# A change to a kernel

A Trainium2 kernel in raw Bass. Each change is traced through the code before it is run; then its result is given, and at the end why.

## The inputs

From the reference program:

~~~python
D_MODEL = 1024
BATCH = 1
SEQ = 512
DEPTH = 1
HEAD_DIM = 64
BRANCH_WIDTH = 8 * HEAD_DIM
RWKV_HEADS = BRANCH_WIDTH // HEAD_DIM
RWKV_WIDTH = BRANCH_WIDTH
RWKV_W_LORA = 64
RWKV_A_LORA = 64
RWKV_G_LORA = 128
RWKV_LN_EPS = 64e-5
NSA_HEADS = BRANCH_WIDTH // HEAD_DIM
NSA_KV_GROUPS = 2
NSA_WIDTH = BRANCH_WIDTH
NSA_KV_WIDTH = NSA_KV_GROUPS * HEAD_DIM
CMP_STRIDE = 16
CMP_LEN = 2 * CMP_STRIDE
CMP_HIDDEN = 256
SEL_BLOCK = 64
SEL_TOPK = 16
SEL_OVERLAP_W = (1.0, 2.0, 2.0, 2.0, 1.0)
SEL_FORCE_SCORE = 1e4
NSA_WINDOW = 512
Q_BLOCK = 128
SWA_HEADS = BRANCH_WIDTH // HEAD_DIM
SWA_KV_HEADS = 2
SWA_WIDTH = BRANCH_WIDTH
SWA_KV_WIDTH = SWA_KV_HEADS * HEAD_DIM
SWA_WINDOW = 128
REL_BUCKETS = 32
REL_MAX_DIST = 1024
FFN_HIDDEN = ((8 * D_MODEL + 3 * 256 - 1) // (3 * 256)) * 256
N_BRANCHES = 3
NORM_EPS = 1e-6
NEG_INF = -1e30
RWKV_COLS = 3 * RWKV_WIDTH + RWKV_W_LORA + RWKV_A_LORA + RWKV_G_LORA
NSA_COLS = NSA_WIDTH + 6 * NSA_KV_WIDTH + 3 * NSA_HEADS
~~~

The reference program's inputs, by name, type and shape:

~~~text
x: float32 [1, 512, 1024]
norm_pre_mix: float32 [1, 1024]
norm_post_mix: float32 [1, 1024]
norm_pre_ffn: float32 [1, 1024]
norm_post_ffn: float32 [1, 1024]
w_in: float32 [1, 1024, 6936]
rwkv_mu: float32 [1, 1792]
rwkv_w0: float32 [1, 512]
rwkv_w2: float32 [1, 64, 512]
rwkv_a0: float32 [1, 512]
rwkv_a2: float32 [1, 64, 512]
rwkv_g2: float32 [1, 128, 512]
rwkv_k_k: float32 [1, 512]
rwkv_k_a: float32 [1, 512]
rwkv_r_k: float32 [1, 8, 64]
rwkv_ln_w: float32 [1, 512]
rwkv_ln_b: float32 [1, 512]
nsa_pe_k: float32 [1, 32, 64]
nsa_pe_v: float32 [1, 32, 64]
nsa_ck_w1: float32 [1, 2048, 256]
nsa_ck_w2: float32 [1, 256, 64]
nsa_cv_w1: float32 [1, 2048, 256]
nsa_cv_w2: float32 [1, 256, 64]
swa_sinks: float32 [1, 8]
rel_bias: float32 [32, 16]
w_branch: float32 [1, 3, 512, 1024]
w_out: float32 [1, 1024, 1024]
ffn_w_gate: float32 [1, 1024, 2816]
ffn_w_up: float32 [1, 1024, 2816]
ffn_w_down: float32 [1, 2816, 1024]
~~~

## The kernel

This version passes the check below. Parts that the changes do not touch are left out, as marked.

~~~python
import numpy as np
import concourse.bass as bass
from concourse import mybir
F32 = mybir.dt.float32
F32R = mybir.dt.float32r
ALU = mybir.AluOpType
ACT = mybir.ActivationFunctionType
AX = mybir.AxisListType
T, D, P = 512, 1024, 128
HD, NH = 64, 8
BW = NH * HD
KC = D // P
# ... lines 13 to 15 left out
FFN = 2816
NF = FFN // P
NCMP = T // 16 - 1
WIN = 128
C = 64
CH = 256
NEG = -1e30
EPS, LN_EPS = 1e-6, 64e-5
BUCKET0 = list(range(16)) + [16, 21, 27, 35, 46, 59, 77, 99, 128, 166, 216, 280, 363, 470]
PAR = {}
# ... lines 26 to 28 left out
    PAR[_name] = _row
# ... lines 30 to 66 left out
JOBS = []
# ... lines 68 to 91 left out
OUT0 = len(JOBS)
for _n in range(KC):
    JOBS.append(("out", _n, 0, 8))
FF0 = len(JOBS)
# ... lines 96 to 98 left out
DN0 = len(JOBS)
DPARTS = [6, 6, 5, 5]
for _d in range(KC):
    for _q in range(4):
        JOBS.append(("down", _d, _q, DPARTS[_q]))
NJ = len(JOBS)
NRAW, NSPL = 4, 2
POOL_HI = [n for n in range(NS0, MERGE0) if not CMP0 <= n < CMP1 + NGG]
# ... lines 107 to 112 stand in the diff
    return sum(not is_cmp(m) for m in range(n))
def width_of(n):
    return 8 if is_cmp(n) else JOBS[n][3]
def loaded_value(n):
    return 16 * sum(LOADS[m] for m in range(n % NRAW, n + 1, NRAW))
# ... lines 118 to 150 left out
    kind, i, j, b = STEPS[step]
# ... lines 152 to 157 left out
def build(nc, x, w_in, w_branch, w_out, w_gate, w_up, w_down, w2, a2, g2, ck1, ck2, cv1, cv2, sinks, rel_bias,
          par1, par2, con, hot, out):
    base = 16512
    class Region:
        def __init__(self, at):
            self.at = at
        def take(self, name, shape, dt=F32):
            n = (4 * int(np.prod(shape[1:])) + 31) // 32 * 32
            t = nc.alloc_sbuf_tensor_at(name, list(shape), dt, offset=self.at)
            self.at += n
            return t
# ... lines 169 to 171 left out
    MISC = per.take("MISC", [P, 96])
    RINV = per.take("RINV", [P, T])
    SQ = per.take("SQ", [P, 2, T])
    SSUM = per.take("SSUM", [P, T])
    WRAW = per.take("WRAW", [P, NRAW, 8, P])
    WHI = per.take("WHI", [P, NSPL, 8, P], F32R)
    WLO = per.take("WLO", [P, NSPL, 8, P], F32R)
    HHI = per.take("HHI", [P, KC, T], F32R)
    HLO = per.take("HLO", [P, KC, T], F32R)
    Z = per.at
    KB = 1024
    def at(name, kb, shape, dt=F32):
        return Region(Z + int(kb * KB)).take(name, shape, dt)
# ... lines 185 to 209 left out
    NQ = at("NQ", 110.5, [P, 10, T])
# ... lines 211 to 218 left out
    TB = at("TB", 74, [P, NH, T])
# ... lines 220 to 235 left out
    MHI = at("MHI", 0, [P, KC, T], F32R)
    MLO = at("MLO", 72, [P, KC, T], F32R)
# ... lines 238 to 251 stand in the diff
    SNK = MISC[:, 0:8]
    EPSC = MISC[:, 8:10]
    PCS = MISC[:, 10:18]
    STAT = MISC[:, 18:42].rearrange("p (a b) -> p a b", b=6)
# ... lines 256 to 261 stand in the diff
        c = CON[name] - NCONP
        return MASK[:, c:c + n]
    def par(name, i):
        return PARC[:, PAR[name] + i:PAR[name] + i + 1]
    bias_rows = nc.dram_tensor("bias_rows", (8, 1024), F32, kind="Internal").ap()
    spilled = nc.dram_tensor("spilled", (len(SPILLED), P, T), F32, kind="Internal").ap()
    def stage(n):
        e = SPILLED.index(n)
        return SQ[:, e % NSTAGE, :]
# ... lines 271 to 276 stand in the diff
    w_loaded = [sem(f"w_loaded{s}") for s in range(NRAW)]
    spill_out = [sem(f"spill_out{e}") for e in range(NSTAGE)]
    swq_in, gates_in = sem("swq_in"), [sem(f"gates_in{s}") for s in range(2)]
    w_hi, w_lo, dense_done, dense_evac = sem("w_hi"), sem("w_lo"), sem("dense_done"), sem("dense_evac")
    prow_T, prow_ok, rel_mm, rel_ok, rel_tbl = sem("prow_T"), sem("prow_ok"), sem("rel_mm"), sem("rel_ok"), sem("rel_tbl")
    rel_in, sc_used = sem("rel_in"), sem("sc_used")
    xT_done, xsq_ok, xlo_ok, xsum_ok = sem("xT_done"), sem("xsq_ok"), sem("xlo_ok"), sem("xsum_ok")
    norm_ss, norm_std, norm_rinv = sem("norm_ss"), sem("norm_std"), sem("norm_rinv")
    mixed_ok, tanh_ok, eps_ok = sem("mixed_ok"), sem("tanh_ok"), sem("eps_ok")
    zmm_done, sig_ok = sem("zmm_done"), sem("sig_ok")
    kk_raw, kk_sq, kk_ss, kk_std, kk_rinv, kk_bc, kk_ok = (sem(s) for s in (
        "kk_raw", "kk_sq", "kk_ss", "kk_std", "kk_rinv", "kk_bc", "kk_ok"))
    selt_in = sem("selt_in")
    cum_ok = sem("cum_ok")
    exp_ok, arbk_ok, ag_mm, bkend_ok, vt_T, vt_ok, bkt_T, bkt_ok = (sem(s) for s in (
        "exp_ok", "arbk_ok", "ag_mm", "bkend_ok", "vt_T", "vt_ok", "bkt_T", "bkt_ok"))
    am_ok, x0_ok, xc0_ok, g_ok, u_mm, ui_ok, xc_mm, xs_mm, xc_ok, xs_ok = (sem(s) for s in (
        "am_ok", "x0_ok", "xc0_ok", "g_ok", "u_mm", "ui_ok", "xc_mm", "xs_mm", "xc_ok", "xs_ok"))
    t1_mm, t1_ok, sa_mm, sa_dve, sa_act, s_mm, ys_mm, y_ok, st_ok = (sem(s) for s in (
        "t1_mm", "t1_ok", "sa_mm", "sa_dve", "sa_act", "s_mm", "ys_mm", "y_ok", "st_ok"))
    gn_mean, gn_c, gn_sq, gn_var, gn_std, gn_bp, gn_bmm, gn_b, gn_rinv, gn_bc, gn_n, gn_aff, gn_ok = (sem(s) for s in (
        "gn_mean", "gn_c", "gn_sq", "gn_var", "gn_std", "gn_bp", "gn_bmm", "gn_b", "gn_rinv", "gn_bc", "gn_n", "gn_aff", "gn_ok"))
    vtok_T, vtok_ok, gl_ok, gl_T, glt_ok = (sem(s) for s in ("vtok_T", "vtok_ok", "gl_ok", "gl_T", "glt_ok"))
    xsplit_ok, cmp_read, hg_u, hg_t, hg_ok, kv_mm, kv_ok = (sem(s) for s in (
        "xsplit_ok", "cmp_read", "hg_u", "hg_t", "hg_ok", "kv_mm", "kv_ok"))
    qk_mm, sc_ok, p_exp, rd_ok, p_ok, snk_ok, p_T, pt_dve, pt_act, pv_mm, o_ev = (sem(s) for s in (
        "qk_mm", "sc_ok", "p_exp", "rd_ok", "p_ok", "snk_ok", "p_T", "pt_dve", "pt_act", "pv_mm", "o_ev"))
# ... lines 304 to 313 stand in the diff
        "dn_sq", "dn_sum", "dn_gain", "dn_T", "tok_act", "fin_ok", "out_stored"))
    def chunked(w, c0, n=P):
# ... lines 316 to 322 stand in the diff
        if kind == "rwkv":
            return [(every, full, chunked(w_in, P * i))]
        if kind == "nsa":
            return [(every, full, chunked(w_in, NSA0 + P * i))]
# ... lines 327 to 330 left out
        if kind == "cmp":
            return [(every, full, chunked((ck1, cv1)[i][part * 4 * P:(part + 1) * 4 * P, :], 0, CH))]
        if kind == "branch" and i % 3 == 0:
            return [(every, full, chunked(w_branch[0], P * (i // 3)))]
        if kind == "branch":
# ... lines 336 to 342 stand in the diff
    def spilled_before(eng, n):
        jobs = [m for m in SPILLED if m < n]
        for s in spill_out:
            mine = [m for m in jobs if spill_sem(m) is s]
            if mine:
# ... lines 348 to 354 stand in the diff
        def do(self, ins):
            self.n += 1
            ins.then_inc(self.sem, 1)
        def link(self, ins):
            self.do(ins)
            self.eng.wait_ge(self.sem, self.n)
        def settle(self):
            self.eng.wait_ge(self.sem, self.n)
    block = nc.Block()
    with block:
        @block.sync
        def _(sp):
            for c in range(2):
                sp.dma_start(XTOK0[:, :, 512 * c:512 * c + 512], x.rearrange("(t p) d -> p t d", p=P)[:, :, 512 * c:512 * c + 512])\
                    .then_inc((x_in, xtok_in)[c], 16)
            for n in range(FF0):
                if n < 2:
                    sp.wait_ge((x_in, xtok_in)[n], 16)
                if n - 4 in SPILLED:
                    sp.wait_ge(dense_evac, group_of(n - 4) + 1)
                    sp.dma_start(spilled[SPILLED.index(n - 4)], stage(n - 4)).then_inc(spill_sem(n - 4), 16)
                if n == ATT_JOB + 3:
                    sp.wait_ge(gn_ok, 4)
                    spilled_before(sp, SW0 + 6)
                    sp.dma_start(SWQ[:, :, :], spilled[0:6].rearrange("b p t -> p b t")).then_inc(swq_in, 16)
                for d in range(GS, KC):
                    if n == MERGE0 + max(1, 3 * (d - 2)):
                        sp.wait_ge(pv_mm, NSA_STEPS)
                        if d >= 5:
                            sp.wait_ge(mt_ok, d - 4)
                        spilled_before(sp, GC0)
                        at0, e0 = 3 * d % 15, 6 + 3 * (d - GS)
                        sp.dma_start(GATES[:, at0:at0 + 3, :], spilled[e0:e0 + 3].rearrange("b p t -> p b t"))\
                            .then_inc(gates_in[(d - GS) % 2], 16)
                if n >= NRAW:
# ... lines 390 to 398 stand in the diff
                    n = FF0 + u
                    sp.wait_ge(w_lo, i * 4 + (n - NRAW + 1))
                    sp.dma_start(WRAW[:, n % NRAW, :, :],
                                 (wg, wu)[u % 2][:, :, bass.ds(i * (2 * P) + P * (u // 2), P)])\
                        .then_inc(w_loaded[n % NRAW], 16)
            wd = w_down.rearrange("(k p) n -> p k n", p=P)
            with sp.Fori(0, KC) as i:
                k0 = 0
                for q in range(4):
                    n = DN0 + q
                    sp.wait_ge(w_lo, i * 4 + (n - NRAW + 1))
                    sp.dma_start(WRAW[:, n % NRAW, 0:DPARTS[q], :],
                                 wd[:, k0:k0 + DPARTS[q], bass.ds(i * P, P)]).then_inc(w_loaded[n % NRAW], 16)
                    k0 += DPARTS[q]
            for n in range(8):
                sp.wait_ge(fin_ok, n + 1)
                cols = slice(512 * (n // 4), 512 * (n // 4) + 512)
                sp.dma_start(out.rearrange("(t p) d -> p t d", p=P)[:, n % 4, cols], OTOK[:, n % 4, cols])\
                    .then_inc(out_stored, 16)
            sp.wait_ge(out_stored, 128)
        @block.gpsimd
        def _(pool):
            pool.memset(TBL[:, :], NEG).then_inc(rel_tbl, 1)
# ... lines 422 to 429 stand in the diff
                if n in POOL_HI:
                    pool.wait_ge(w_loaded[n % NRAW], loaded_value(n))
                    pool.wait_ge(dense_done, n - NSPL + 1)
                    hi_part(n, 0, width_of(n)).then_inc(w_hi, 1)
                pool.wait_ge(w_hi, n + 1)
                lo_part(n, width_of(n)).then_inc(w_lo, 1)
# ... lines 436 to 438 left out
            def split_upto(count):
                while split["at"] < min(count, int(_ends[-1])):
                    n = NS0 + int(np.sum(_ends <= split["at"]))
                    k = 8 - (int(_ends[n - NS0]) - split["at"])
                    if k == 0:
                        pool.wait_ge(w_loaded[n % NRAW], loaded_value(n))
                        pool.wait_ge(dense_done, n - NSPL + 1)
                    hi = hi_part(n, k, k + 2)
# ... lines 447 to 453 left out
                    lo = pool.tensor_tensor(WLO[:, n % NSPL, k:k + 2, :], WRAW[:, n % NRAW, k:k + 2, :],
# ... lines 455 to 486 left out
            split_upto(int(_ends[-1]))
            for n in range(MERGE0, FF0):
# ... lines 489 to 497 stand in the diff
                for u in range(4):
                    pool.wait_ge(w_hi, i * 4 + (FF0 + u + 1))
                    lo_part(FF0 + u, 8).then_inc(w_lo, 1)
            with pool.Fori(0, KC) as i:
                for q in range(4):
                    pool.wait_ge(w_hi, i * 4 + (DN0 + q + 1))
                    lo_part(DN0 + q, DPARTS[q]).then_inc(w_lo, 1)
        @block.scalar
        def _(act):
            act.dma_start(CONP[:, :], con[:, 0:NCONP]).then_inc(con_in, 16)
            act.dma_start(PRAW[0:NPAR1, 0, :], par1).then_inc(par_in, 16)
            act.dma_start(PRAW[0:NPAR2, 1, :], par2).then_inc(par_in, 16)
            act.wait_ge(eps_ok, 1)
            act.activation(MISC[:, 70:72], EPSC, ACT.Square)
# ... lines 512 to 521 stand in the diff
                act.wait_ge(xT_done, k + 1)
                act.activation(HHI[:, k, :], R[k % 4][:, :], ACT.Identity, scale=par("g_pre_mix", k))
                if k >= 2:
                    act.wait_ge(xsum_ok, k - 1)
                act.activation(SQ[:, k % 2, :], R[k % 4][:, :], ACT.Square).then_inc(xsq_ok, 1)
                if k == 3:
# ... lines 528 to 534 left out
                    act.dma_start(SNK, bass.AP(sinks.tensor, 0, [[0, P], [1, NH]])).then_inc(hot_in, 16)
# ... lines 536 to 622 left out
            for m in range(4):
                act.wait_ge(gn_n, m + 1)
                act.activation(TMP[:, m, :], TMP[:, m, :], ACT.Identity, scale=par("ln_w", m),
                               bias=par("ln_b", m)).then_inc(gn_aff, 1)
# ... lines 627 to 637 left out
            def exps(n):
# ... lines 639 to 648 left out
                for g in range(2):
                    act.wait_ge(sc_ok, 2 * n + g + 1)
                    last = act.activation(EB[:, n % 3, g, 0:w], EB[:, n % 3, g, 0:w], ACT.Exp, scale=-1.0,
                                          bias=st[:, g:g + 1], accum_out=st[:, 2 + g:3 + g])
# ... lines 653 to 670 left out
            for b in range(3):
                for m in range(4):
# ... lines 673 to 675 left out
                    act.activation(OHI[:, b, m, :], O[:, b, m, :], ACT.Copy).then_inc(ohi_ok, 1)
            hi_part(MERGE0 + 1)
            act.wait_ge(dense_evac, group_of(MERGE0 - 1) + 1)
            n = MERGE0 + 2
            for d in range(KC):
                if d >= GS:
                    act.wait_ge(gates_in[(d - GS) % 2], 16 * ((d - GS) // 2 + 1))
                for b in range(3):
                    i = 3 * d % 15 + b
                    act.activation(GATES[:, i, :], GATES[:, i, :], ACT.Sigmoid).then_inc(gsig_ok, 1)
                    hi_part(n)
# ... lines 687 to 718 stand in the diff
                act.activation(WHI[:, n % NSPL, 0:chunks, :], WRAW[:, n % NRAW, 0:chunks, :],
                               ACT.Copy).then_inc(w_hi, 1)
            def ffn_act(f, i):
                act.wait_ge(ff_gate, i * 2 + (f + 1))
                act.activation(FT[:, 3 * (f % 2) + 1, :], FT[:, 3 * (f % 2), :], ACT.Sigmoid).then_inc(ff_sig, 1)
# ... lines 724 to 730 stand in the diff
                hi_loop(FF0 + 4, i, 8)
                hi_loop(FF0 + 5, i, 8)
                ffn_act(1, i)
            i = NF // 2 - 1
            hi_loop(FF0 + 2, i, 8)
            hi_loop(FF0 + 3, i, 8)
            ffn_act(0, i)
# ... lines 738 to 750 stand in the diff
                    act.wait_ge(dn_sum, added)
                act.activation(SQ[:, 0, :], DB[b][:, :], ACT.Square).then_inc(dn_sq, 1)
            def token_copy(at0, b, count):
                act.wait_ge(dn_T, count)
                act.activation(OTOK[:, :, at0], R[2 + b][:, :].rearrange("p (t n) -> p t n", t=4), ACT.Copy)                   .then_inc(tok_act, 1)
            def down_act(i, b):
# ... lines 757 to 759 left out
                for q in (2, 3):
                    hi_loop(DN0 + 4 * b + q, i * 2, DPARTS[q])
                token_copy(bass.ds(i * (2 * P) + (b - 1) * P, P), 1 - b, i * 2 + (b + 2))
            down_act(0, 1)
            with act.Fori(1, KC // 2) as i:
# ... lines 765 to 771 stand in the diff
        def _(dve):
            chain = Chain(dve, "dve_chain")
            link, do = chain.link, chain.do
            state = {"evac": 0}
            def evac_rinv(n, dst):
                dve.wait_ge(dense_done, n + 1)
                return dve.tensor_tensor(dst, DB[group_of(n) % 2][:, :], RINV[:, :], ALU.mult)
            def evac(n):
# ... lines 780 to 783 left out
                if kind in ("nsa", "swa") and i < 4:
                    dst = NQ[:, i, :] if kind == "nsa" else stage(n)
                    dve.wait_ge(dense_done, n + 1)
                    ins = dve.scalar_tensor_tensor(out=dst, in0=DB[group_of(n) % 2][:, :], scalar=HD ** -0.5,
# ... lines 788 to 837 left out
            for n in range(NS0):
                cur = PSH[:, n % 2, 1:T + 1]
                dve.wait_ge(dense_done, n + 1)
                ins = dve.tensor_tensor(cur, DB[n % 2][:, :], RINV[:, :], ALU.mult)
# ... lines 842 to 892 left out
            every = lambda name: mask(name, C).unsqueeze(1).broadcast_to([P, NH, C])
# ... lines 894 to 1031 left out
            def bias_of(tiles, h, at0, n, step=1):
                full = tiles[:, h, :]
                return bass.AP(full.tensor, full.offset + at0, [list(full.ap[0]), [-step, n]])
            def scores(n):
# ... lines 1036 to 1039 left out
                if kind == "cmp":
# ... lines 1041 to 1043 left out
                    for g in range(2):
                        full = TB[:, 4 * g, :]
# ... lines 1046 to 1101 left out
            for d in range(KC):
                gates = GATES[:, 3 * d % 15:3 * d % 15 + 3, :]
                for b in range(3):
                    dve.wait_ge(gsig_ok, 3 * d + b + 1)
                    dve.wait_ge(dense_done, n + 1)
                    if b == 0:
                        if d >= 2:
                            dve.wait_ge(mhi_ok, d - 1)
                        ins = dve.tensor_tensor(MT[:, d % 2, :], DB[group_of(n) % 2][:, :], gates[:, 0, :], ALU.mult)
                    else:
                        ins = dve.tensor_tensor(DSH2[:, b - 1, :], DB[group_of(n) % 2][:, :], gates[:, b, :], ALU.mult)
                    ins.then_inc(dense_evac, 1)
                    dve.wait_ge(dense_evac, group_of(n) + 1)
                    if b:
                        ins = dve.tensor_tensor(MT[:, d % 2, :], MT[:, d % 2, :], DSH2[:, b - 1, :], ALU.add)
                        if b == 1:
                            link(ins)
                        else:
                            ins.then_inc(mt_ok, 1)
                    n += 1
# ... lines 1122 to 1163 stand in the diff
                    dve.wait_ge(dense_done, i * 4 + (FF0 + 2 * f + 1))
                    dve.tensor_tensor(FT[:, b, :], DB4[2 * f][:, :], RINV[:, :], ALU.mult).then_inc(ff_gate, 1)
# ... lines 1166 to 1169 left out
                    dve.tensor_tensor(FT[:, b, :], FT[:, b + 1, :], RINV[:, :], ALU.mult).then_inc(ff_x, 1)
                    dve.wait_ge(ff_x, i * 4 + (2 * f + 2))
                    dve.wait_ge(dense_done, i * 4 + (FF0 + 2 * f + 2))
                    dve.tensor_tensor(FT[:, b + 2, :], FT[:, b, :], DB4[2 * f + 1][:, :], ALU.mult).then_inc(ff_hid, 1)
                    dve.wait_ge(ff_hi, i * 2 + (f + 1))
# ... lines 1175 to 1184 stand in the diff
                for b in range(2):
                    dve.wait_ge(dn_sq, i * 2 + (b + 1))
                    dve.tensor_tensor(SSUM[:, :], SSUM[:, :], SQ[:, 0, :], ALU.add).then_inc(dn_sum, 1)
                    dve.wait_ge(dn_T, i * 2 + (b + 1))
# ... lines 1189 to 1201 stand in the diff
        def _(pe):
            dense = {"n": 0, "k": 0}
            def rhs(n, k):
                kind, i, part, _ = JOBS[n]
                if kind == "cmp":
                    kv, c = i, 4 * part + k
# ... lines 1208 to 1215 stand in the diff
                pe.matmul(dst, WHI[:, s, k, :], hi, start=start, stop=False)
                pe.matmul(dst, WHI[:, s, k, :], lo, start=False, stop=False)
                return pe.matmul(dst, WLO[:, s, k, :], hi, start=False, stop=stop)
            def cmp_product(n, k, hi, lo, start, stop):
                dst, cols = R[5][0:2 * NCMP, 0:CH], slice(2 * k, 2 * k + 2)
                whi, wlo = (w[:, n % NSPL, cols, :].rearrange("p k n -> p (k n)") for w in (WHI, WLO))
# ... lines 1222 to 1224 left out
            def steps(count):
                for _ in range(count):
                    n, k = dense["n"], dense["k"]
                    kind, i, part, chunks = JOBS[n]
                    g = group_of(n)
                    if k == 0:
                        pe.wait_ge(w_lo, n + 1)
                        if g >= 2 and kind != "cmp":
                            pe.wait_ge(dense_evac, g - 1)
                        if kind == "cmp":
                            pe.wait_ge(xsplit_ok, i + 1)
                            if i == 1 and part == 0:
                                pe.wait_ge(cmp_read, 1)
                        if kind == "branch":
# ... lines 1239 to 1246 stand in the diff
                    else:
                        last = product(DB[g % 2][:, :], n, k, hi, lo, k == 0, k == chunks - 1)
                    dense["k"] += 1
                    if k == chunks - 1:
                        last.then_inc(dense_done, 1)
                        dense["n"], dense["k"] = n + 1, 0
            def fill(point):
                steps(FILL[point])
            def tr(dst, src, n=P):
                return pe.transpose(dst, src, ident[0:n, 0:n])
# ... lines 1257 to 1259 left out
            tr(R[5][:, 0:NPAR2], PRAW[0:NPAR2, 1, :], NPAR2).then_inc(prow_T, 1)
# ... lines 1261 to 1498 left out
            def pv(n):
                kind, i, j, b = STEPS[n]
                o = group_of_step(n)
                pe.wait_ge(pt_dve, n + 1)
                pe.wait_ge(pt_act, n + 1)
                opens = n == 0 or group_of_step(n - 1) != o
                if opens and o >= 2:
                    pe.wait_ge(o_ev, o - 1)
                bank = R[4 + o % 2]
                if kind == "cmp":
                    for m in range(4):
                        for g in range(2):
                            last = pe.matmul(bank[half[g], m * P:(m + 1) * P], VCZ[:, m, g, :], PTB[:, n % 2, g, 0:P],
                                             start=m == 0, stop=False, skip_group_check=True)
                else:
                    kb = keys_of(n) // P
                    if kind == "swa" and n == NSA_STEPS:
                        pe.wait_ge(vtok_ok, 4)
                    for k in range(kb):
                        for g in range(2):
                            last = pe.matmul(bank[half[g], j * P:(j + 1) * P], VT[:, b, i + 1 - kb + k, half[g]],
                                             PTB[:, n % 2, g, k * P:(k + 1) * P], start=opens and k == 0,
                                             stop=k == kb - 1, skip_group_check=True)
                last.then_inc(pv_mm, 1)
# ... lines 1523 to 1567 stand in the diff
                for f in range(2):
# ... lines 1569 to 1584 stand in the diff
                pe.wait_ge(tok_act, copied)
                for t in range(4):
                    last = tr(R[2 + b][:, t * P:(t + 1) * P], OF[:, b, t * P:(t + 1) * P])
                last.then_inc(dn_T, 1)
            def down_tile(i, b):
                first = isinstance(i, int)
                k0 = 0
                for q in range(4):
                    n = DN0 + 4 * b + q
                    pe.wait_ge(w_lo, i * 8 + (n + 1))
                    if q == 3 and first and b == 0:
                        pe.wait_ge(ff_lo, NF)
                    if q == 0 and not first:
                        pe.wait_ge(dn_gain, i * 2 + (b - 1))
                    for k in range(DPARTS[q]):
                        last = product(DB[b][:, :], n, k, DHI[:, k0 + k, :], DLO[:, k0 + k, :],
                                       k0 + k == 0, k0 + k == NF - 1)
                    last.then_inc(dense_done, 1)
                    k0 += DPARTS[q]
# ... lines 1604 to 1610 stand in the diff
                    down_tile(i, b)
            pe.wait_ge(dn_sum, KC)
            for t in range(4):
                last = pe.matmul(R[0][:, t:t + 1], SSUM[:, t * P:(t + 1) * P], ones[:, 0:1], start=True, stop=True)
            last.then_inc(norm_ss, 1)
# ... lines 1616 to 1641 left out
~~~

## The check

Each version is built for the chip and then run in the instruction-level simulator with its race detector on. The run must end, and the outputs must be finite and agree with the reference within bounds. A version can fail by a data race, a semaphore race, a deadlock, NaN or inf, wrong values, a read of memory that it has not written, or a refusal by the build. The simulator fills memory that was never written with NaN and refuses most reads of bytes that still belong to an earlier tile.

## Change 1, to the kernel above

~~~diff
--- before.py
+++ after.py
@@ -107,6 +107,13 @@
 SPILLED = [n for n in range(SW0, GC0) if JOBS[n][0] != "cmp"]
 NSTAGE = 2
 LOADS = [2 if (j[0] in ("nsa", "swa") and j[1] < 4) or (j[0] == "branch" and j[1] % 3) else 1 for j in JOBS]
+HOME = {OUT0 + 2: NSPL, OUT0 + 3: NSPL + 1, OUT0 + 4: NSPL + 2, OUT0 + 5: NSPL + 3, FF0: NSPL, FF0 + 1: NSPL + 1}
+FREE = {OUT0 + 2: OUT0, OUT0 + 3: OUT0, OUT0 + 4: OUT0, OUT0 + 5: OUT0, OUT0 + 6: OUT0 + 1, OUT0 + 7: OUT0 + 2,
+        FF0: OUT0 + 3, FF0 + 1: OUT0 + 4, FF0 + 2: FF0, FF0 + 3: FF0}
+def slot_of(n):
+    return HOME.get(n, n % NSPL)
+def slot_free(n):
+    return FREE.get(n, n - NSPL + 1)
 def is_cmp(n):
     return JOBS[n][0] == "cmp"
 def group_of(n):
@@ -238,14 +245,16 @@
     MT = at("MT", 122, [P, 2, T])
     DSH2 = at("DSH2", 126, [P, 2, T])
     XTOK = at("XTOK", 24, [P, 4, D])
-    OT = at("OT", 40, [P, KC, T])
-    X1 = at("X1", 116, [P, KC, T])
+    XWHI = at("XWHI", 40, [P, 4, 8, P], F32R)
+    XWLO = at("XWLO", 56, [P, 4, 8, P], F32R)
+    GPM = at("GPM", 16, [P, D])
+    OX = at("OX", 100, [P, 2, D])
+    X1TOK = at("X1TOK", 116, [P, 4, D])
     DHI = at("DHI", 0, [P, NF, T], F32R)
     DLO = at("DLO", 44, [P, NF, T], F32R)
     FT = at("FT", 88, [P, 6, T])
     OF = at("OF", 100, [P, 2, T])
     OTOK = Region(Z - 32 * KB).take("OTOK", [P, 4, D])
-    X1TOK = Region(Z - 16 * KB).take("X1TOK", [P, 4, D])
     HOT = at("HOT", 24, [33, 1024])
     TBL = at("TBL", 28, [33, 16])
     VR = at("VR", 29, [8, 1024])
@@ -256,6 +265,9 @@
     CMAX, CWT = MISC[:, 42:50], MISC[:, 50:58]
     NSNK = MISC[:, 72:80]
     RTOK = MISC[:, 66:70]
+    OSS, OSTD, OBIAS, ORINV, XSS, XRINV = (MISC[:, a:b] for a, b in (
+        (18, 26), (26, 30), (30, 34), (34, 38), (38, 42), (42, 46)))
+    DIAG = SSUM[:, :].rearrange("p (t n) -> p t n", t=4)
     assert Z + 132.9 * KB <= 229344, (Z + 132.9 * KB)
     ident, bones, ones = CONP[:, 0:128], CONP[:, 128:256], CONP[:, 256:384]
     def mask(name, n=128):
@@ -271,6 +283,13 @@
     psum = [nc.alloc_psum_tensor(f"ps{n}", [P, T], F32) for n in range(8)]
     DB, R = psum[0:2], psum[2:8]
     DB4 = [DB[0], DB[1], R[0], R[1]]
+    def out_bank(t, dh):
+        return psum[(2, 3, 4, 5, 0, 1, 6, 7)[4 * dh + t]]
+    def x1_block(h, k):
+        return psum[(2, 3, 0, 1, 2, 3, 4, 6)[4 * h + k // 2]][:, 256 * (k % 2):256 * (k % 2) + 256]
+    def split_of(n):
+        s = slot_of(n)
+        return (WHI[:, s, :, :], WLO[:, s, :, :]) if s < NSPL else (XWHI[:, s - NSPL, :, :], XWLO[:, s - NSPL, :, :])
     sem = lambda name: nc.alloc_semaphore(name)
     con_in, x_in, par_in, wsmall_in, hot_in = sem("con_in"), sem("x_in"), sem("par_in"), sem("wsmall_in"), sem("hot_in")
     tb_in, tbs_in, g2_in, cw2_in, rows_out = sem("tb_in"), sem("tbs_in"), sem("g2_in"), sem("cw2_in"), sem("rows_out")
@@ -304,10 +323,10 @@
     zero_ok, hi_piece = sem("zero_ok"), sem("hi_piece")
     ohi_ok, olo_ok, gsig_ok, mt_ok, mhi_ok, mlo_ok = (sem(s) for s in (
         "ohi_ok", "olo_ok", "gsig_ok", "mt_ok", "mhi_ok", "mlo_ok"))
-    xtok_in, x1T, x1T_ok, out_sq, out_sum = (sem(s) for s in (
-        "xtok_in", "x1T", "x1T_ok", "out_sq", "out_sum"))
-    o_scaled, x1_ok, h2hi_ok, h2lo_ok, x1_sq, x1_ss = (sem(s) for s in (
-        "o_scaled", "x1_ok", "h2hi_ok", "h2lo_ok", "x1_sq", "x1_ss"))
+    xtok_in, gpm_in, out_t, o_sq, o_bias, o_std, ox_ok = (sem(s) for s in (
+        "xtok_in", "gpm_in", "out_t", "o_sq", "o_bias", "o_std", "ox_ok"))
+    x1_ok, x1T, x1_sq, x1_std, h2hi_ok, h2lo_ok, diag_ok = (sem(s) for s in (
+        "x1_ok", "x1T", "x1_sq", "x1_std", "h2hi_ok", "h2lo_ok", "diag_ok"))
     ff_gate, ff_sig, ff_x, ff_hid, ff_hi, ff_lo = (sem(s) for s in (
         "ff_gate", "ff_sig", "ff_x", "ff_hid", "ff_hi", "ff_lo"))
     dn_sq, dn_sum, dn_gain, dn_T, tok_act, fin_ok, out_stored = (sem(s) for s in (
@@ -316,7 +335,7 @@
         return w.rearrange("(k p) n -> p k n", p=P)[:, :, c0:c0 + n]
     def job_sources(n):
         kind, i, part, _ = JOBS[n]
-        every, full = slice(0, P), slice(0, CH if kind == "cmp" else P)
+        every, full = slice(0, P), slice(0, {"cmp": CH, "out": T}.get(kind, P))
         if kind in ("nsa", "swa") and i < 4:
             c = (NSA0 if kind == "nsa" else SWA0) + HD * i
             return [(every, slice(0, HD), chunked(w_in, c, HD)), (every, slice(HD, P), chunked(w_in, c + 4 * HD, HD))]
@@ -336,7 +355,7 @@
             heads = w_branch[i % 3].rearrange("(g j d) n -> g d j n", g=2, d=HD)
             return [(slice(HD * g, HD * g + HD), full, heads[g][:, :, P * (i // 3):P * (i // 3) + P]) for g in range(2)]
         if kind == "out":
-            return [(every, full, chunked(w_out, P * i))]
+            return [(every, full, chunked(w_out, T * (i // 4), T)[:, 2 * (i % 4):2 * (i % 4) + 2, :])]
         raise ValueError(kind)
     def spill_sem(n):
         return spill_out[SPILLED.index(n) % NSTAGE]
@@ -348,7 +367,8 @@
                 eng.wait_ge(s, 16 * len(mine))
     def raw_of(n):
         slot = WRAW[:, n % NRAW, 0:width_of(n), :]
-        return slot.rearrange("p k n -> p (k n)").rearrange("p (k n) -> p k n", n=CH) if is_cmp(n) else slot
+        wide = {"cmp": CH, "out": T}.get(JOBS[n][0])
+        return slot.rearrange("p k n -> p (k n)").rearrange("p (k n) -> p k n", n=wide) if wide else slot
     class Chain:
         def __init__(self, eng, name):
             self.eng, self.sem, self.n = eng, nc.alloc_semaphore(name), 0
@@ -390,9 +410,9 @@
                     sp.wait_ge(w_lo, n - NRAW + 1)
                 for part, cols, src in job_sources(n):
                     sp.dma_start(raw_of(n)[part, :, cols], src).then_inc(w_loaded[n % NRAW], 16)
-                if n == OUT0 + 3:
-                    sp.wait_ge(dense_done, OUT0)
-                    sp.dma_start(XTOK[:, :, :], x.rearrange("(t p) d -> p t d", p=P)).then_inc(xtok_in, 16)
+            sp.wait_ge(dense_done, OUT0)
+            sp.dma_start(XTOK[:, :, :], x.rearrange("(t p) d -> p t d", p=P)).then_inc(xtok_in, 16)
+            sp.dma_start(GPM[:, :], bass.AP(par1.tensor, par1.offset + P * PAR["g_post_mix"], [[0, P], [1, D]])).then_inc(gpm_in, 16)
             wg, wu = (w.rearrange("(k p) n -> p k n", p=P) for w in (w_gate, w_up))
             with sp.Fori(0, NF // 2) as i:
                 for u in range(4):
@@ -422,8 +442,9 @@
             pool.wait_ge(rel_tbl, 1)
             pool.dma_start(TBL[0:32, :], rel_bias).then_inc(rel_in, 16)
             def lo_part(n, chunks):
-                return pool.tensor_tensor(WLO[:, n % NSPL, 0:chunks, :], WRAW[:, n % NRAW, 0:chunks, :],
-                                          WHI[:, n % NSPL, 0:chunks, :].bitcast(F32), ALU.subtract)
+                hi, lo = split_of(n)
+                return pool.tensor_tensor(lo[:, 0:chunks, :], WRAW[:, n % NRAW, 0:chunks, :],
+                                          hi[:, 0:chunks, :].bitcast(F32), ALU.subtract)
             def hi_part(n, k0, k1):
                 return pool.tensor_copy(WHI[:, n % NSPL, k0:k1, :], WRAW[:, n % NRAW, k0:k1, :])
             def whole_tile(n):
@@ -489,9 +510,11 @@
                 whole_tile(n)
             for u in range(4):
                 if u == 2:
-                    for k in range(KC):
-                        pool.wait_ge(o_scaled, k + 1)
-                        pool.tensor_tensor(X1[:, k, :], X1[:, k, :], OT[:, k, :], ALU.add).then_inc(x1_ok, 1)
+                    pool.wait_ge(xtok_in, 32)
+                    for n in range(8):
+                        t, cols = n // 2, slice(T * (n % 2), T * (n % 2) + T)
+                        pool.wait_ge(ox_ok, n + 1)
+                        pool.tensor_tensor(X1TOK[:, t, cols], OX[:, t % 2, cols], XTOK[:, t, cols], ALU.add).then_inc(x1_ok, 1)
                 pool.wait_ge(w_hi, FF0 + u + 1)
                 lo_part(FF0 + u, 8).then_inc(w_lo, 1)
             with pool.Fori(1, NF // 2) as i:
@@ -512,10 +535,10 @@
             def hi_part(n):
                 act.wait_ge(w_loaded[n % NRAW], loaded_value(n))
                 if n >= NSPL:
-                    act.wait_ge(dense_done, n - NSPL + 1)
+                    act.wait_ge(dense_done, slot_free(n))
                 if n in (CMP0, MERGE0):
                     act.wait_ge(w_hi, n)
-                act.activation(WHI[:, n % NSPL, 0:width_of(n), :], WRAW[:, n % NRAW, 0:width_of(n), :],
+                act.activation(split_of(n)[0][:, 0:width_of(n), :], WRAW[:, n % NRAW, 0:width_of(n), :],
                                ACT.Copy).then_inc(w_hi, 1)
             act.wait_ge(prow_ok, 2)
             for k in range(KC):
@@ -687,32 +710,50 @@
                     n += 1
                 act.wait_ge(mt_ok, d + 1)
                 act.activation(MHI[:, d, :], MT[:, d % 2, :], ACT.Copy).then_inc(mhi_ok, 1)
-            for d in range(KC):
-                if n < FF0:
-                    hi_part(n)
-                    n += 1
-                act.wait_ge(dense_evac, group_of(OUT0 + d) + 1)
-                if d >= 2:
-                    act.wait_ge(out_sum, d - 1)
-                act.activation(SQ[:, d % 2, :], OT[:, d, :], ACT.Square).then_inc(out_sq, 1)
-            assert n == FF0
-            def first_hi(m):
-                act.wait_ge(w_loaded[(FF0 + m) % NRAW], loaded_value(FF0 + m))
-                act.wait_ge(dense_done, FF0 + m - NSPL + 1)
-                act.activation(WHI[:, (FF0 + m) % NSPL, :, :], WRAW[:, (FF0 + m) % NRAW, :, :], ACT.Copy).then_inc(w_hi, 1)
-            first_hi(0)
-            act.wait_ge(norm_ss, 2)
-            act.activation(SQ[:, 0, :], R[4][:, :], ACT.Sqrt, scale=1.0 / D, bias=EPSC[:, 0:1]).then_inc(norm_std, 1)
-            first_hi(1)
-            act.wait_ge(norm_rinv, 1)
-            for k in range(KC):
-                act.wait_ge(x1_ok, k + 1)
-                act.activation(HHI[:, k, :], X1[:, k, :], ACT.Identity, scale=par("g_pre_ffn", k)).then_inc(h2hi_ok, 1)
-                if k >= 2:
-                    act.wait_ge(x1_ss, k - 1)
-                act.activation(SQ[:, k % 2, :], X1[:, k, :], ACT.Square).then_inc(x1_sq, 1)
-            act.wait_ge(norm_ss, 3)
-            act.activation(SQ[:, 0, :], R[4][:, :], ACT.Sqrt, scale=1.0 / D, bias=EPSC[:, 0:1]).then_inc(norm_std, 1)
+            assert n == OUT0 + 2
+            for n in range(OUT0 + 2, FF0):
+                hi_part(n)
+            act.wait_ge(dense_done, OUT0 + 4)
+            for t in range(4):
+                if t >= 2:
+                    act.wait_ge(o_sq, t - 1)
+                act.activation(SQ[:, t % 2, :], out_bank(t, 0)[:, :], ACT.Square, accum_out=OSS[:, t:t + 1]).then_inc(o_sq, 1)
+            hi_part(FF0)
+            hi_part(FF0 + 1)
+            def out_stats(t):
+                if t < 3:
+                    act.wait_ge(out_t, t + 1)
+                else:
+                    act.wait_ge(dense_done, FF0)
+                act.wait_ge(o_sq, 3 + t)
+                act.activation(SQ[:, t % 2, :], out_bank(t, 1)[:, :], ACT.Square, accum_out=OSS[:, 4 + t:5 + t]).then_inc(o_sq, 1)
+                act.wait_ge(o_sq, 5 + t)
+                act.wait_ge(o_bias, 1)
+                act.activation(OSTD[:, t:t + 1], OSS[:, 4 + t:5 + t], ACT.Sqrt, scale=1.0 / D,
+                               bias=OBIAS[:, t:t + 1]).then_inc(o_std, 1)
+            def x1_stats(t):
+                act.wait_ge(x1_ok, 2 * t + 2)
+                act.activation(XTOK[:, t, :], X1TOK[:, t, :], ACT.Square,
+                               accum_out=XSS[:, t:t + 1]).then_inc(x1_sq, 1)
+            def h2_high(h):
+                act.wait_ge(x1T, 2 * h + 2)
+                for k in range(KC):
+                    act.activation(HHI[:, k, 256 * h:256 * h + 256], x1_block(h, k), ACT.Identity,
+                                   scale=par("g_pre_ffn", k)).then_inc(h2hi_ok, 1)
+            out_stats(0)
+            out_stats(1)
+            x1_stats(0)
+            out_stats(2)
+            x1_stats(1)
+            h2_high(0)
+            out_stats(3)
+            x1_stats(2)
+            h2_high(1)
+            x1_stats(3)
+            act.wait_ge(x1_sq, 4)
+            act.activation(XRINV, XSS, ACT.Sqrt, scale=1.0 / D, bias=EPSC[:, 0:1]).then_inc(x1_std, 1)
+            hi_part(FF0 + 2)
+            hi_part(FF0 + 3)
             def hi_loop(n, i, chunks):
                 act.wait_ge(w_loaded[n % NRAW], i * 16 + loaded_value(n))
                 act.wait_ge(dense_done, i * 4 + (n - NSPL + 1))
@@ -724,7 +765,11 @@
                 act.wait_ge(ff_hid, i * 2 + (f + 1))
                 act.activation(DHI[:, bass.ds(i * 2 + f, 1), :],
                                FT[:, 3 * (f % 2) + 2, :], ACT.Copy).then_inc(ff_hi, 1)
-            with act.Fori(0, NF // 2 - 1) as i:
+            ffn_act(0, 0)
+            hi_loop(FF0 + 4, 0, 8)
+            hi_loop(FF0 + 5, 0, 8)
+            ffn_act(1, 0)
+            with act.Fori(1, NF // 2 - 1) as i:
                 hi_loop(FF0 + 2, i, 8)
                 hi_loop(FF0 + 3, i, 8)
                 ffn_act(0, i)
@@ -738,13 +783,8 @@
             hi_loop(DN0, 0, DPARTS[0])
             ffn_act(1, i)
             hi_loop(DN0 + 1, 0, DPARTS[1])
-            act.wait_ge(dense_done, DN0)
-            for n in range(0, 8, 2):
-                act.wait_ge(x1T, KC + n + 1)
-                act.activation(X1TOK[:, n // 2, 0:512], R[2 + n % 4][:, :], ACT.Copy).then_inc(tok_act, 1)
             for q in (2, 3):
                 hi_loop(DN0 + q, 0, DPARTS[q])
-            act.wait_ge(norm_rinv, 2)
             def square(b, ended, added):
                 act.wait_ge(dense_done, ended)
                 if added is not None:
@@ -765,7 +805,7 @@
                 for b in range(2):
                     down_act(i, b)
             square(1, NJ, KC - 1)
-            act.wait_ge(norm_ss, 4)
+            act.wait_ge(norm_ss, 3)
             act.activation(RTOK, R[0][:, 0:4], ACT.Sqrt, scale=1.0 / D, bias=EPSC[:, 0:1]).then_inc(norm_std, 1)
             token_copy(slice((KC - 1) * P, KC * P), 1, KC + 2)
         @block.vector
@@ -1122,42 +1162,37 @@
                 dve.wait_ge(mhi_ok, d + 1)
                 dve.tensor_tensor(MLO[:, d, :], MT[:, d % 2, :], MHI[:, d, :].bitcast(F32), ALU.subtract).then_inc(mlo_ok, 1)
             dve.wait_ge(mlo_ok, KC)
-            for d in range(KC):
-                if d == 5:
-                    for k in range(KC):
-                        dve.wait_ge(x1T, k + 1)
-                        dve.tensor_copy(X1[:, k, :], R[k % 4][:, :]).then_inc(x1T_ok, 1)
-                dve.wait_ge(dense_done, n + 1)
-                dve.tensor_copy(OT[:, d, :], DB[group_of(n) % 2][:, :]).then_inc(dense_evac, 1)
-                dve.wait_ge(dense_evac, group_of(n) + 1)
-                n += 1
-                if d == KC - 1:
-                    continue
-                dve.wait_ge(out_sq, d + 1)
-                if d == 0:
-                    dve.tensor_copy(SSUM[:, :], SQ[:, 0, :]).then_inc(out_sum, 1)
-                else:
-                    dve.wait_ge(out_sum, d)
-                    dve.tensor_tensor(SSUM[:, :], SSUM[:, :], SQ[:, d % 2, :], ALU.add).then_inc(out_sum, 1)
-            assert n == FF0
-            dve.wait_ge(norm_std, 2)
-            dve.reciprocal(RINV[:, :], SQ[:, 0, :]).then_inc(norm_rinv, 1)
+            dve.wait_ge(o_sq, 4)
+            dve.tensor_scalar(OBIAS, OSS[:, 0:4], 1.0 / D, EPS, ALU.mult, ALU.add).then_inc(o_bias, 1)
+            dve.wait_ge(gpm_in, 16)
+            def x_out(t):
+                dve.wait_ge(o_std, t + 1)
+                link(dve.reciprocal(ORINV[:, t:t + 1], OSTD[:, t:t + 1]))
+                for dh in range(2):
+                    if t >= 2:
+                        dve.wait_ge(x1_ok, 2 * (t - 2) + dh + 1)
+                    cols = slice(T * dh, T * dh + T)
+                    dve.scalar_tensor_tensor(out=OX[:, t % 2, cols], in0=out_bank(t, dh)[:, :], scalar=ORINV[:, t:t + 1],
+                                             in1=GPM[:, cols], op0=ALU.mult, op1=ALU.mult).then_inc(ox_ok, 1)
+            def h2_low(h):
+                for k in range(KC):
+                    dve.wait_ge(h2hi_ok, 8 * h + 2 * (k // 2) + 2)
+                    cols = slice(256 * h, 256 * h + 256)
+                    dve.scalar_tensor_tensor(out=HLO[:, k, cols], in0=x1_block(h, k), scalar=par("g_pre_ffn", k),
+                                             in1=HHI[:, k, cols].bitcast(F32), op0=ALU.mult, op1=ALU.subtract).then_inc(h2lo_ok, 1)
+            x_out(0)
+            x_out(1)
+            x_out(2)
+            h2_low(0)
+            x_out(3)
+            h2_low(1)
+            dve.wait_ge(x1_std, 1)
+            link(dve.reciprocal(XRINV, XRINV))
+            for t in range(4):
+                dve.tensor_scalar(DIAG[:, t, :], ident, XRINV[:, t:t + 1], None, ALU.mult).then_inc(diag_ok, 1)
+            dve.wait_ge(norm_ss, 2)
+            dve.tensor_copy(RINV[:, :], R[5][:, :]).then_inc(norm_rinv, 1)
             dve.wait_ge(norm_rinv, 1)
-            dve.wait_ge(x1T_ok, KC)
-            def scale_o(k):
-                dve.scalar_tensor_tensor(out=OT[:, k, :], in0=OT[:, k, :], scalar=par("g_post_mix", k), in1=RINV[:, :],
-                                         op0=ALU.mult, op1=ALU.mult).then_inc(o_scaled, 1)
-            scale_o(0)
-            scale_o(1)
-            for k in range(KC):
-                if k + 2 < KC:
-                    scale_o(k + 2)
-                dve.wait_ge(h2hi_ok, k + 1)
-                dve.scalar_tensor_tensor(out=HLO[:, k, :], in0=X1[:, k, :], scalar=par("g_pre_ffn", k),
-                                         in1=HHI[:, k, :].bitcast(F32), op0=ALU.mult, op1=ALU.subtract).then_inc(h2lo_ok, 1)
-            dve.wait_ge(norm_std, 3)
-            dve.reciprocal(RINV[:, :], SQ[:, 0, :]).then_inc(norm_rinv, 1)
-            dve.wait_ge(norm_rinv, 2)
             with dve.Fori(0, NF // 2) as i:
                 for f in range(2):
                     b = 3 * f
@@ -1175,10 +1210,7 @@
                     dve.tensor_tensor(DLO[:, bass.ds(i * 2 + f, 1), :], FT[:, b + 2, :],
                                       DHI[:, bass.ds(i * 2 + f, 1), :].bitcast(F32), ALU.subtract).then_inc(ff_lo, 1)
                     dve.wait_ge(ff_lo, i * 2 + (f + 1))
-            dve.wait_ge(dense_done, DN0)
-            for n in range(1, 8, 2):
-                dve.wait_ge(x1T, KC + n + 1)
-                dve.tensor_copy(X1TOK[:, n // 2, 512:1024], R[2 + n % 4][:, :]).then_inc(x1T_ok, 1)
+            dve.memset(OF[:, 0, 0:1], 0.0).then_inc(tok_act, 4)
             dve.memset(SSUM[:, :], 0.0).then_inc(dn_T, 2)
             dve.wait_ge(dn_T, 2)
             with dve.Fori(0, KC // 2) as i:
@@ -1189,13 +1221,12 @@
                     gain = PARC[:, bass.ds(i * 2 + (PAR["g_post_ffn"] + b), 1)]
                     dve.tensor_tensor(OF[:, b, :], DB[b][:, :], gain.broadcast_to([P, T]), ALU.mult).then_inc(dn_gain, 1)
                     dve.wait_ge(dn_sum, i * 2 + (b + 1))
-            dve.wait_ge(norm_std, 4)
+            dve.wait_ge(norm_std, 2)
             link(dve.reciprocal(RTOK, RTOK))
             for n in range(8):
                 t, cols = n % 4, slice(512 * (n // 4), 512 * (n // 4) + 512)
                 if n % 4 == 0:
                     dve.wait_ge(tok_act, 4 + KC // 2 * (n // 4 + 1))
-                    dve.wait_ge(x1T_ok, KC + 4)
                 dve.scalar_tensor_tensor(out=OTOK[:, t, cols], in0=OTOK[:, t, cols], scalar=RTOK[:, t:t + 1],
                                          in1=X1TOK[:, t, cols], op0=ALU.mult, op1=ALU.add).then_inc(fin_ok, 1)
         @block.tensor
@@ -1208,8 +1239,6 @@
                     return XHI[:, kv, c, :], XLO[:, kv, c, :]
                 if kind == "branch":
                     return OHI[:, i % 3, k, :], OLO[:, i % 3, k, :]
-                if kind == "out":
-                    return MHI[:, k, :], MLO[:, k, :]
                 return HHI[:, k, :], HLO[:, k, :]
             def product(dst, n, k, hi, lo, start, stop):
                 s = n % NSPL
@@ -1239,8 +1268,6 @@
                             pe.wait_ge(olo_ok, 4 * (i % 3) + 4)
                     if n == 0:
                         pe.wait_ge(xlo_ok, k + 1)
-                    if n == OUT0:
-                        pe.wait_ge(mlo_ok, k + 1)
                     hi, lo = rhs(n, k)
                     if kind == "cmp":
                         last = cmp_product(n, k, hi, lo, part == 0 and k == 0, part == 3 and k == 3)
@@ -1523,45 +1550,74 @@
             for n in range(NST + 3):
                 if n < NST:
                     qk(n)
-                if n >= 3:
-                    pv(n - 3)
                 fill(PT_ATT + n)
                 if 2 <= n < NST + 2:
                     p_transpose(n - 2)
+                if n >= 3:
+                    pv(n - 3)
             fill(PT_SPLIT)
             assert dense["n"] == MERGE0
             steps(sum(j[3] for j in JOBS[MERGE0:OUT0]))
-            steps(8 * 5)
-            pe.wait_ge(xtok_in, 32)
-            for k in range(KC):
-                if k >= 4:
-                    pe.wait_ge(x1T_ok, k - 3)
-                for t in range(4):
-                    last = tr(R[k % 4][:, t * P:(t + 1) * P], XTOK[:, t, k * P:(k + 1) * P])
+            def out_product(dst, j, kk, t, start, stop):
+                k, cols = 2 * (j % 4) + kk, slice(t * P, (t + 1) * P)
+                whi, wlo = (w.rearrange("p k n -> p (k n)")[:, T * kk:T * kk + T] for w in split_of(OUT0 + j))
+                pe.matmul(dst, MHI[:, k, cols], whi, start=start, stop=False)
+                pe.matmul(dst, MLO[:, k, cols], whi, start=False, stop=False)
+                return pe.matmul(dst, MHI[:, k, cols], wlo, start=False, stop=stop)
+            def x1_transposes(t):
+                for k in range(KC):
+                    last = tr(x1_block(t // 2, k)[:, P * (t % 2):P * (t % 2) + P], X1TOK[:, t, k * P:(k + 1) * P])
                 last.then_inc(x1T, 1)
-            steps(8 * (KC - 5))
-            pe.wait_ge(out_sum, KC - 1)
-            pe.matmul(R[4][:, :], ones, SSUM[:, :], start=True, stop=False)
-            pe.wait_ge(out_sq, KC)
-            pe.matmul(R[4][:, :], ones, SQ[:, (KC - 1) % 2, :], start=False, stop=True).then_inc(norm_ss, 1)
+            for j in range(4):
+                pe.wait_ge(w_lo, OUT0 + j + 1)
+                for kk in range(2):
+                    pe.wait_ge(mlo_ok, 2 * j + kk + 1)
+                    for t in range(4):
+                        last = out_product(out_bank(t, 0)[:, :], j, kk, t, j == 0 and kk == 0, j == 3 and kk == 1)
+                last.then_inc(dense_done, 1)
+            pe.wait_ge(dense_evac, group_of(OUT0))
+            for t in range(4):
+                for j in range(4, 8):
+                    if t == 0:
+                        pe.wait_ge(w_lo, OUT0 + j + 1)
+                    for kk in range(2):
+                        last = out_product(out_bank(t, 1)[:, :], j, kk, t, j == 4 and kk == 0, j == 7 and kk == 1)
+                    if t == 3 and j == 4:
+                        pe.wait_ge(x1_ok, 4)
+                        x1_transposes(0)
+                        x1_transposes(1)
+                if t < 3:
+                    last.then_inc(out_t, 1)
+                else:
+                    last.then_inc(dense_done, 4)
+            def first_half_tile(u, h):
+                hi, lo = split_of(FF0 + u)
+                cols = slice(256 * h, 256 * h + 256)
+                for k in range(KC):
+                    if u == 0 and h:
+                        pe.wait_ge(h2lo_ok, 8 + k + 1)
+                    pe.matmul(DB4[u][:, cols], hi[:, k, :], HHI[:, k, cols], start=k == 0, stop=False)
+                    pe.matmul(DB4[u][:, cols], hi[:, k, :], HLO[:, k, cols], start=False, stop=False)
+                    last = pe.matmul(DB4[u][:, cols], lo[:, k, :], HHI[:, k, cols], start=False, stop=k == KC - 1)
+                return last
             def ffn_tile(i, f, u):
                 n = FF0 + 2 * f + u
                 pe.wait_ge(w_lo, i * 4 + (n + 1))
                 for k in range(8):
                     last = product(DB4[2 * f + u][:, :], n, k, HHI[:, k, :], HLO[:, k, :], k == 0, k == 7)
                 last.then_inc(dense_done, 1)
-            pe.wait_ge(x1T_ok, KC)
-            pe.wait_ge(dense_evac, group_of(FF0 - 1) + 1)
-            pe.wait_ge(w_lo, FF0 + 1)
-            for k in range(KC):
-                pe.wait_ge(h2lo_ok, k + 1)
-                last = product(DB4[0][:, :], FF0, k, HHI[:, k, :], HLO[:, k, :], k == 0, k == 7)
-                if k == 7:
-                    last.then_inc(dense_done, 1)
-                pe.wait_ge(x1_sq, k + 1)
-                last = pe.matmul(R[4][:, :], ones, SQ[:, k % 2, :], start=k == 0, stop=k == 7)
-                last.then_inc(x1_ss if k < 7 else norm_ss, 1)
-            ffn_tile(0, 0, 1)
+            pe.wait_ge(h2lo_ok, 8)
+            for u in range(2):
+                pe.wait_ge(w_lo, FF0 + u + 1)
+                first_half_tile(u, 0)
+            pe.wait_ge(x1_ok, 6)
+            x1_transposes(2)
+            pe.wait_ge(x1_ok, 8)
+            x1_transposes(3)
+            first_half_tile(0, 1).then_inc(dense_done, 1)
+            first_half_tile(1, 1).then_inc(dense_done, 1)
+            pe.wait_ge(diag_ok, 4)
+            pe.matmul(R[5][:, :], ones, SSUM[:, :], start=True, stop=True).then_inc(norm_ss, 1)
             ffn_tile(0, 1, 0)
             ffn_tile(0, 1, 1)
             with pe.Fori(1, NF // 2) as i:
@@ -1569,16 +1625,6 @@
                     pe.wait_ge(ff_hid, i * 2 + (f - 1))
                     ffn_tile(i, f, 0)
                     ffn_tile(i, f, 1)
-            for n in range(8):
-                if n >= 4:
-                    if n % 2 == 0:
-                        pe.wait_ge(tok_act, (n - 4) // 2 + 1)
-                    else:
-                        pe.wait_ge(x1T_ok, KC + (n - 4) // 2 + 1)
-                for m in range(4):
-                    last = tr(R[2 + n % 4][:, m * P:(m + 1) * P],
-                              X1[:, 4 * (n % 2) + m, (n // 2) * P:(n // 2 + 1) * P])
-                last.then_inc(x1T, 1)
             pe.wait_ge(ff_lo, NF - 1)
             def output_T(b, gained, copied):
                 pe.wait_ge(dn_gain, gained)
@@ -1604,7 +1650,6 @@
                     if q == 2 and not (first and b == 0):
                         output_T(1 - b, i * 2 + b, 4 if first else i * 2 + (b + 2))
             down_tile(0, 0)
-            pe.wait_ge(x1T_ok, KC + 4)
             down_tile(0, 1)
             with pe.Fori(1, KC // 2) as i:
                 for b in range(2):
~~~

### Trace

1. The hunks, in diff order.
 - HOME/FREE add weight slots 2–5 and release counts.
 - The buffer map drops OT and X1. It adds XWHI 40–56 KB, XWLO 56–72, GPM 16–20, OX 100–108 and X1TOK 116–132.
 - MISC columns 18–46 are renamed; DIAG is a view of SSUM.
 - `out_bank`, `x1_block` and `split_of` are new, as are the semaphores `out_t`, `o_sq`, `o_bias`, `o_std`, `ox_ok`, `x1_std`, `diag_ok` and `gpm_in`.
 - `out` jobs load two k-chunks by 512 columns.
 - SP loads XTOK and GPM after the loop. Pool adds x1 in token layout.
 - ACT, DVE and PE get a new output projection, norm and first FFN tile.
 - PE moves `pv(n - 3)` behind `p_transpose(n - 2)`.
 - The tail counts of `norm_ss`, `norm_std` and `norm_rinv` change.

2. Weight slots. OUT0 and OUT0+1 use slots OUT0%2 and the other; OUT0+2..5 use 2..5. OUT0+6 reuses OUT0's slot after `dense_done` OUT0+1, and OUT0+7 after OUT0+2. FF0 reuses slot 2 (OUT0+2's) after OUT0+3, and FF0+1 slot 3 after OUT0+4. FF0+2 and FF0+3 take slots 0/1 after FF0. `lo_part` follows `w_hi`, so it inherits the same release. PE reads OUT and FF0, FF0+1 by `split_of`; `product` uses n%2 for FF0+2 on, which agrees. Every reuse follows its reader.

3. Is the source layout consistent? `raw_of` gives [P,2,512]; the source is chunks 2*(i%4) and the next, columns 512*(i//4). PE takes `T * kk` within the flattened slot and k = 2*(j%4)+kk. For j=5, kk=1: k=3, columns 512–1023. This matches out_bank(t,1).

4. SP order. The OUT0+7 load needs `w_lo` OUT0+4, and that hi needs only `dense_done` OUT0, so SP gets through. XTOK then brings `xtok_in` to 32. The FF0 load waits for `w_lo` FF0-3 = OUT0+5, which frees its raw slot. No cycle. GPM takes eight rows of par1 from `PAR["g_post_mix"]`; the PAR table is left out, so whether that row lies within par1 cannot be confirmed.

5. SBUF overlap. XTOK, GPM and the XW slots are written after `dense_done` OUT0, when PE has ended its OHI/OLO reads. GATES' address is left out; DVE reads it slightly later than that count, so an overlap in 16–72 KB would matter, but none is shown. X1TOK covers MT and DSH2; DVE waits for `mlo_ok` KC before any `ox_ok`, and MT's ACT reads precede `mhi_ok`. OX and OF overlap at 100–104: OF is first written after `x1_std`, which needs all eight Pool adds. DLO[0] at 44 KB lies on FF0+1's weights; it is written after the `ff_hid` that needed `dense_done` FF0+2. DHI covers MHI, GPM and XTOK, all finished by then.

6. PE, first half. Four groups run in psum 2–5, one per bank, each with one start at k=0. `mlo_ok` 2j+kk+1 equals k+1. The banks' attention readers finished, since OLO depends on every pv, which waits for `pt_dve` and `pt_act`. Second-half banks are 0, 1, 6, 7; `dense_evac` ≥ group_of(OUT0) is exactly every earlier evacuation, so DB0 and DB1 are free.

7. Counts. The j loop gives `dense_done` OUT0+1..OUT0+4, and the last product adds 4 to reach FF0. ACT's first squares wait for OUT0+4. The SQ waits in `out_stats` are `o_sq` 3,4,5,6, covering the square two back. Its own result waits are 5..8, correct against 4 + (t+1). DVE's OBIAS waits for 4. SQ's earlier spill DMAs finished before `gates_in`.

8. Could ACT and DVE collide on a bank? `x_out(t)` follows `o_std` t+1, after both squares of token t; ACT's next reads are other banks. `h2_low` waits for 8h+2*(k//2)+2, thus both ACT halves of that bank. Closed by that line; the Trainium skill makes even read with read a collision.

9. Transposes. Tokens 0 and 1 go to psum 2,3,0,1 after `x1_ok` 4, so `x_out` has read those banks. The open token-3 group is in psum 7. Tokens 2 and 3 go to 2,3,4,6: `h2lo_ok` 8 freed 2 and 3, and `x1_ok` 6 freed 4 and 6. Token 3's 5 and 7 stay untouched. First FFN halves use 0 and 1 after `h2lo_ok` 8. The second half's start clears bits over the bank, as the Trainium skill states, but the finished columns 0–255 keep their data.

10. Deadlock around `x1_ok` 4? PE stops in t=3 with `out_t` at 3. ACT runs stats 0 and 1, DVE `x_out` 0 and 1, Pool adds four. Pool's prior lo tiles FF0 and FF0+1 have their hi from ACT before `out_stats`. PE resumes, `x1T` reaches 2, `h2_high(0)` runs, then `out_stats(3)` sees FF0. `x_out(3)` yields `x1_ok` 8, `x1T` 4, `h2_high(1)`, `x1_stats(3)` and `x1_std`. It advances.

11. RINV. ones × DIAG gives XRINV[n,t] at column 128t+n in every partition, which is the FFN token order. R[5] was read by `x_out(3)`, before `x1_std`. x1 itself is O × rinv × gain + x, and HHI/HLO come from x1 × g_pre_ffn; RINV scales afterwards as before. `norm_ss` is 2 here and 3 at the end; `norm_std` 2; `norm_rinv` first reaches 1 here, as the old first wait implies.

12. FFN loop. Iteration 0 is peeled; hi tiles FF0+2 and FF0+3 come from `hi_part`. FF0+4 waits for `dense_done` FF0+3 and FF0+5 for FF0+4. The loop from 1 continues the same sequence. PE's R[0] and R[1] are free, since `h2lo_ok` 16 was waited for.

13. Tail. The memset adds 4 to `tok_act`; ACT's first increment waits for `dn_T` 3, which PE raises only after `tok_act` 4. So no wait is met by two orders. OF's memset precedes the memset whose `dn_T` DVE waits for; VectorE is strict FIFO. X1TOK's removed waits are covered by the `x1_ok` chain.

14. Attention reorder. `pv(n-3)` still waits for `pt_dve` n-2. Transposing step n-2 first would hang only if its probabilities waited for that pv. The copies' two PTB slots need only pv(n-4), issued one trip earlier. The DVE and ACT loops and `p_transpose` are left out, so an evacuation placed ahead of step n-2's probabilities cannot be excluded.

15. Weighing. No printed line yields a fault. The riskiest new access is the transposes into six former output banks, closed by `pe.wait_ge(x1_ok, 4)`, `pe.wait_ge(h2lo_ok, 8)` and `pe.wait_ge(x1_ok, 6)`. The remaining risk is the unseen pv ordering (a hang) and unseen addresses. The forecast is a pass.

Verdict before the run: it passes the check (chance of passing: 77 in 100).

### Result

The version failed with a data race.

~~~text
RaceCondition: Single-core race (core 0)
READ(XWHI_115) without proper synchronization with prior op WRITE(DLO_121) which is DVE instruction #778, but this READ is only synchronized with DVE instructions through #777.
Prior Instruction I-3827 : DVE TensorTensor out=[dt.float32r@DLO_121_set:R[DVE_tmp_3834][[11264, 128], [1, 512]]] in=[dt.float32@FT_122_set+1024:[[3072, 128], [1, 512]], dt.float32@DHI_120_set:R[DVE_tmp_3832][[11264, 128], [1, 512]]] op=AluOpType.subtract  update:S[ff_lo]++1
Current Instruction I-1179 :  PL TensorTensor wait:S[w_hi]>=R[Pool_tmp_1176] out=[dt.float32r@XWLO_116_set+1024:[[4096, 128], [1, 1024]]] in=[dt.float32@WRAW_55_set:[[4096, 128], [1, 1024]], dt.float32@XWHI_115_set+1024:[[4096, 128], [1, 1024]]] op=AluOpType.subtract  update:S[w_lo]++1
~~~

## Trying a fix

Pool instruction I-1179 reads XWHI at +1024, slot 1, while DVE instruction #778 has written DLO there without being ordered before it. Its `w_hi` wait takes a register, so it stands in `pool.Fori(1, NF // 2)`. There `lo_part(FF0 + u, 8)` now calls `split_of`, and `HOME` sends FF0 and FF0 + 1 to XWHI and XWLO on every trip. That placement holds only for trip 0. From trip 1, `hi_loop` writes and `product` reads slot n % NSPL of WHI and WLO, so the wrong half would be subtracted too. The repair can name a tile outside `HOME` with the same raw slot and parity. FF0 + 4 + u does that, and keeps `HOME` for the first tiles. The DN0 calls and `hi_loop` need no change.

~~~diff
--- before.py
+++ after.py
@@ -521,5 +521,5 @@
                 for u in range(4):
                     pool.wait_ge(w_hi, i * 4 + (FF0 + u + 1))
-                    lo_part(FF0 + u, 8).then_inc(w_lo, 1)
+                    lo_part(FF0 + 4 + u, 8).then_inc(w_lo, 1)
             with pool.Fori(0, KC) as i:
                 for q in range(4):
~~~

Adding 4 leaves n % NRAW and n % NSPL unchanged and takes the tile out of `HOME`, so Pool subtracts the WHI half that ACT wrote and fills the WLO half that PE reads. No wait or count changes, and XWHI is not read after trip 0. The remaining risk is a fault hidden in the down projection or the token tail, or wrong values from the new norm; their counts agree on recounting, so a pass is likely. Chance of passing: 88 in 100.

The patched version passed the check.

The run confirms the slot names in Pool's loop as the fault: with one printed line changed, the race is gone and the values agree. It was not run on a chip. The patch cures the fault. It adds no wait and gives up no part of the change; the first tiles keep their own slots. The printed code shows no other place to mend: the `lo_part(DN0 + q, DPARTS[q])` calls name tiles outside `HOME`.

## Why change 1 failed

The rule comes from the code: a tile's hi part, its lo part and PE's read must use one slot. A chip would be harmed too: the WLO slot would keep an old tile, and the XWLO writes at 56–64 KB would land on DLO[6] to DLO[9], in later trips after DVE filled them. Before the change, `WLO[:, n % NSPL, 0:chunks, :]` in `lo_part` protected these lines.

The trace in hindsight. Step 12 left the fault out. It followed ACT's hi tiles and PE's banks, but never the Pool loop, whose header and body are printed. Step 2 said "`lo_part` follows `w_hi`, so it inherits the same release", assuming that each name meant one tile. Evaluating `split_of(FF0)` at i = 1 gives slot 2, against ACT's `n % NSPL`. Step 2's "which agrees" fails for the later tiles that reuse the names `FF0` and `FF0 + 1`.

Step 5 noticed that DLO[0] lies on `FF0 + 1`'s weights, then closed it with the `ff_hid` that needed `dense_done` FF0+2. That covers the first tile's PE reads, not Pool's repeated XWHI reads and XWLO writes. Step 2's "Every reuse follows its reader" and step 15's "No printed line yields a fault" fall with it. The counts in steps 3, 4, 7, 9 and 13 hold on recount.

To carry over. When a slot function gains exceptions keyed by job number, evaluate it inside every hardware loop that reuses those numbers for later tiles, on the writer, the Pool lo pass and the PE reader alike.
